# A change to a kernel

A Trainium2 kernel in Tile. Each change is traced through the code before it is run; then its result is given, and at the end why.

## The inputs

From the reference program:

~~~python
D_MODEL = 1024
BATCH = 1
SEQ = 256
DEPTH = 2
CHUNK = 64
N_A_LAYERS = max(1, DEPTH // 2)
N_B_LAYERS = DEPTH - N_A_LAYERS
GLA_HEADS = 4
GLA_DK = D_MODEL // 2 // GLA_HEADS
GLA_DV = D_MODEL // GLA_HEADS
GLA_GATE_RANK = 16
GLA_GATE_TAU = 16.0
GLA_HK = GLA_HEADS * GLA_DK
GLA_HV = GLA_HEADS * GLA_DV
GLA_IN = 2 * GLA_HK + 2 * GLA_HV + GLA_GATE_RANK
DIFF_HEADS = 8
DIFF_DH = D_MODEL // (2 * DIFF_HEADS)
DIFF_DV = 2 * DIFF_DH
DIFF_QK = DIFF_HEADS * DIFF_DH
Q_BLOCK = 128
REL_BUCKETS = 32
REL_MAX_DIST = 128
MOE_GROUPS = 4
MOE_EXPERTS_PER_GROUP = 4
MOE_EXPERTS = MOE_GROUPS * MOE_EXPERTS_PER_GROUP
MOE_TOPK = 2
MOE_FF = D_MODEL // 2
DEEPNORM_ALPHA = (2.0 * DEPTH) ** 0.25
DEEPNORM_BETA = (8.0 * DEPTH) ** -0.25
LN_EPS = 1e-5
NEG_INF = -1e30
D_CONV = 256
CONV_GROUPS = 4
CONV_WIDTH = 3
D_GMLP = 256
GMLP_HEADS = 4
GMLP_HEAD_DIM = D_GMLP // GMLP_HEADS
GMLP_CHUNK = 128
HEAD_DIM = 64
NSA_HEADS = 8
NSA_KV_HEADS = 2
NSA_GROUP = NSA_HEADS // NSA_KV_HEADS
def setup_inputs(seed=0):
    out = dict(first_inputs(seed))
    for name, value in second_inputs(seed + 1).items():
        if name != "x":
            out[name + "_2"] = value
    return out
def setup_inputs(seed=0):
    import zlib
    import numpy as np
    out = dict(_drawn_inputs(seed))
    spreads = {}
    factors = {'b_lam_k1': 8.0, 'b_lam_q2': 8.0, 'b_g_sub': 3.939, 'ck_b1_2': 2.935}
    for name, (base, spread) in spreads.items():
        noise = np.random.default_rng([zlib.crc32(name.encode()), seed]).standard_normal(out[name].shape)
        drawn = base * np.exp(spread * noise) if base else spread * noise
        out[name] = jnp.asarray(drawn.astype(out[name].dtype))
    for name, factor in factors.items():
        out[name] = (out[name] * factor).astype(out[name].dtype)
    return out
~~~

## The kernel

This version passes the check below. Parts that the changes do not touch are left out, as marked.

~~~python
import math
from contextlib import ExitStack
import concourse.bass as bass
import concourse.tile as tile
from concourse import mybir
from concourse.masks import make_identity
from concourse._compat import with_exitstack
F32 = mybir.dt.float32
F32R = mybir.dt.float32r
BF16 = mybir.dt.bfloat16
I32 = mybir.dt.int32
AF = mybir.ActivationFunctionType
# ... lines 13 to 16 left out
P = 128
T = 256
# ... lines 19 to 24 left out
UNIT = 2048
HL = 4
RAW = 5
# ... lines 28 to 37 left out
def block_kernel(ctx: ExitStack, tc: tile.TileContext, A: dict, out: bass.AP, stop=None, cap=CAP):
    nc = tc.nc
    V, S, G, PE = nc.vector, nc.scalar, nc.gpsimd, nc.tensor
# ... lines 41 to 51 left out
    def nm(s):
        uid[0] += 1
        return f"{s}_{uid[0]}"
# ... lines 55 to 58 left out
    def unit(sub=V):
        u = next_unit[0]
        next_unit[0] += 1
        if u == 0:
            r = first
        else:
            r = stream.tile([P, UNIT], F32, tag="raw", name=f"raw{u}", bufs=RAW)
            nc.sync.dma_start(r, A["wts"][u])
        hi = stream.tile([P, UNIT], F32R, tag="hi", name=f"hi{u}", bufs=HL)
        lo = stream.tile([P, UNIT], F32R, tag="lo", name=f"lo{u}", bufs=HL)
        for c in range(2):
            s = slice(c * UNIT // 2, (c + 1) * UNIT // 2)
            for ins in split(hi[:, s], lo[:, s], r[:, s], sub):
                queue_behind(ins)
        return hi, lo
# ... lines 74 to 80 left out
        PE.matmul(o, lh, rh, start=start, stop=False)
        PE.matmul(o, lh, rl, start=False, stop=False)
        return PE.matmul(o, ll, rh, start=False, stop=stop)
    def split(hi, lo, src, sub=V):
        return [S.copy(hi, src), sub.tensor_tensor(lo, src, hi, op=ALU.subtract)]
# ... lines 86 to 88 left out
    first = stream.tile([P, UNIT], F32, tag="raw", name="raw0", bufs=RAW)
    for q in range(2):
        nc.sync.dma_start(x32[:, q * 4:q * 4 + 4, :], A["xT"][:, q * 4:q * 4 + 4, :])
        nc.sync.dma_start(first[:, q * 1024:q * 1024 + 1024], A["wts"][0][:, q * 1024:q * 1024 + 1024])
# ... lines 93 to 104 left out
    V.tensor_scalar(upper, jp, 0.0, None, op0=ALU.is_gt)
# ... lines 106 to 108 left out
    V.tensor_scalar(lower64, jp, 0.0, None, op0=ALU.is_lt)
# ... lines 110 to 115 left out
    V.tensor_scalar(mask_ge, jp, 0.0, None, op0=ALU.is_ge)
# ... lines 117 to 120 left out
    for qb in range(2):
# ... lines 122 to 124 left out
    V.tensor_scalar(cmp_neg, cmp_end, 0.0, NEG, op0=ALU.is_gt, op1=ALU.mult)
    cmp_01 = const.tile([P, 2, 15], F32, name="cmp_01")
    V.tensor_scalar(cmp_01, cmp_end, 0.0, None, op0=ALU.is_le)
# ... lines 128 to 140 left out
        V.tensor_tensor_reduce(out, p, bias, scale=-1.0, scalar=3e38, op0=ALU.add, op1=ALU.min, accum_out=neg_max)
# ... lines 142 to 152 left out
    class LN:
# ... lines 154 to 164 left out
        def _rows(self, tb):
            r, accs = ax[:, tb, :], self.accs[tb]
            halves = [slice(h * 512, (h + 1) * 512) for h in range(2)]
# ... lines 168 to 178 left out
            first, second = [tc.issue_after(i.ins) for i in self.ahead] if self.ahead and tb == 0 else [ExitStack()] * 2
            with first:
# ... lines 181 to 189 left out
        def transposed(self, tb, r, put):
            for q in range(2):
# ... lines 192 to 195 left out
                last = put((slice(None), slice(q * 4, q * 4 + 4), slice(tb * P, tb * P + P)),
# ... lines 197 to 211 left out
    def mm_B(o, x, u, cb, between=None):
        wh, wl = u
        for k in range(NK):
            s = slice(k * 256 + cb * P, k * 256 + cb * P + P)
            last = mm3(o[:, :T], wh[:, s], wl[:, s], x[0][:, k, :], x[1][:, k, :], k == 0, k == NK - 1)
            if between:
                with tc.issue_after(last.ins):
                    between()
    def mm_A(o, x, u, tb, half=None, late=False):
        wh, wl = u
        ts_ = slice(tb * P, tb * P + P)
        n = 256 if half is None else 512
# ... lines 224 to 232 left out
    def out_proj(y, us, tb, accs, first=0, start=True, stop=True):
        ts_ = slice(tb * P, tb * P + P)
        for n, (wh, wl) in enumerate(us):
            order = [(kb, h, p) for kb in range(2) for h in range(2) for p in ((0, wh), (0, wl), (1, wh))]
# ... lines 237 to 240 left out
            for i, (kb, h, (part, w)) in enumerate(order):
                k = first + n * 2 + kb
                s = slice(kb * 1024 + h * 512, kb * 1024 + h * 512 + 512)
# ... lines 244 to 246 left out
    def rows_to_T(r, y, tb, k0, nk, tags):
        for q in range(0, nk, 4):
            n = min(4, nk - q)
# ... lines 250 to 252 left out
            sl = (slice(None), slice(k0 + q, k0 + q + n), slice(tb * P, tb * P + P))
            last = split(y[0][sl], y[1][sl], pt[:, :n * P].rearrange("p (a b) -> p a b", a=n))
        return last
    def gla():
        with ExitStack() as st:
# ... lines 258 to 260 left out
            for q in range(4):
                sl = (slice(None), slice(q * 2, q * 2 + 2), slice(None))
# ... lines 263 to 271 left out
            us = [unit(), unit()]
# ... lines 273 to 279 left out
            S.copy(lrT[0:16, :], pl[:16, :T])
            v = [c.tile([P, D], F32, tag=f"v{tb}", name=f"v{tb}") for tb in range(2)]
            def values(h):
                us = [unit(), unit()]
                po = [ps("ma"), ps("mb")]
                for half in range(2):
                    for tb in range(2):
                        mm_A(po[tb], x, us[half], tb, half)
                for tb in range(2):
                    S.copy(v[tb][:, h * 512:(h + 1) * 512], po[tb])
# ... lines 290 to 299 left out
            values(0)
# ... lines 301 to 316 left out
            values(1)
            scratch = rel_bias()
            qT = c.tile([P, 4, T], F32, name="qT")
            for i in range(2):
                u = unit()
                for cb in range(2):
                    o = ps(("ma", "mb")[cb])
                    mm_B(o, x, u, cb)
                    S.mul(qT[:, i * 2 + cb, :], o[:, :T], 128.0 ** -0.5)
# ... lines 326 to 333 left out
            ur = [unit() for _ in range(4)]
            prev = None
            po = {}
            def norm(tb):
                ss = tiny.tile([P, 4], F32, tag="ss", name=nm("ss"))
                rs = tiny.tile([P, 4], F32, tag="rs4", name=nm("rs4"))
                for h in range(4):
                    sl = slice((h % 2) * 256, (h % 2) * 256 + 256)
                    S.activation(y[:, tb, h * 256:(h + 1) * 256], po[tb][h // 2][:, sl], AF.Square, scale=1.0 / 16.0,
                                 accum_out=ss[:, h:h + 1])
                rsqrt(rs, ss, 4)
                V.tensor_tensor(sg[:, tb, :], sg[:, tb, :], gn, op=ALU.mult)
                for h in range(4):
                    sl = slice((h % 2) * 256, (h % 2) * 256 + 256)
# ... lines 348 to 351 left out
            def new_keys(tb):
                for hp in range(2):
                    pkv = [ps(("ma", "mb")[hp]) for _ in range(2)]
                    added[tb, hp] = pkv
                    for i in range(2):
                        h = hp * 2 + i
                        for half in range(2):
                            pt = slice(half * 64, half * 64 + 64)
# ... lines 360 to 370 left out
            def read(ch):
                tb, half = divmod(ch, 2)
                pt = slice(half * 64, half * 64 + 64)
# ... lines 374 to 391 left out
            def turn(tb):
                yT = [c.tile([P, NK, P], F32R, tag=t, name=nm("yT")) for t in (f"v{tb}", ("la", "kd")[tb])]
                yTs.append(yT)
# ... lines 395 to 398 left out
            us = [unit(), unit()]
# ... lines 400 to 404 left out
            us += [unit(), unit()]
            accs = []
            for tb in range(2):
                if tb:
                    turn(1)
                accs.append([ps("acc"), ps("acc")])
                out_proj(yTs[tb], us, 0, accs[tb])
            return LN(gb, accs), scratch, router
    def moe(layer, ln, wr, rb):
# ... lines 414 to 416 left out
        with ExitStack() as st:
# ... lines 418 to 455 left out
            def weigh(tb):
# ... lines 457 to 462 left out
                ge, gs, es, pr, tmp = t4("ge"), t1("gs"), t4("es"), t4("pr"), c.tile([P, 4, 4], F32, name=nm("tmp"))
# ... lines 464 to 467 left out
                emax, ss = t1("emax"), t1("es_s")
                V.reduce_max(emax, es, axis=AX)
                V.tensor_scalar(pr, es, emax, None, op0=ALU.subtract)
                for a, t in ((ge, gs), (pr, ss)):
# ... lines 472 to 474 left out
                V.tensor_scalar(pr, pr, ss, None, op0=ALU.mult)
                m1, m2, oh1, oh2, pr2 = t1("m1"), t1("m2"), t4("oh1"), t4("oh2"), t4("pr2")
                V.reduce_max(m1, pr, axis=AX)
                first_max(oh1, pr, m1)
                V.scalar_tensor_tensor(pr2, oh1, -2.0, pr, op0=ALU.mult, op1=ALU.add)
# ... lines 480 to 485 left out
                V.tensor_tensor(pr, pr, oh1, op=ALU.mult)
                V.tensor_scalar(pr, pr, gs, None, op0=ALU.mult)
                V.tensor_tensor(comb[:, tb], o[:, :, None].to_broadcast([P, 4, 4]),
                                pr[:, None, :].to_broadcast([P, 4, 4]), op=ALU.mult)
# ... lines 490 to 496 left out
            def group_PT(Pg, tag, bank="acc"):
# ... lines 498 to 501 left out
                S.copy(PT, p[:, :T])
                return PT
            def gather(Pg, rows, banks=("acc", "acc")):
                p = [ps(banks[h]) for h in range(2)]
                for h in range(2):
                    sl = slice(h * 512, (h + 1) * 512)
# ... lines 508 to 510 left out
                    (S.copy if h == 0 else V.tensor_copy)(rows[:, sl], p[h])
            def gathered_T(rows, put, banks=("acc", "acc")):
                for h in range(2):
# ... lines 514 to 517 left out
                    put(slice(h * 4, h * 4 + 4), pt.rearrange("p (a b) -> p a b", a=4))
            hidden_last = []
            def y_parts(yacc, yh, yl):
                for h in range(2):
                    sl = slice(h * 512, (h + 1) * 512)
# ... lines 523 to 527 left out
            def scatter(PT, yh, yl, banks=("acc", "acc")):
                res = []
                for tb in range(2):
                    res.append([ps(banks[h]) for h in range(2)])
                    for h in range(2):
                        sl = slice(h * 512, (h + 1) * 512)
# ... lines 534 to 536 left out
            def add(res):
                for tb in range(2):
                    for h in range(2):
                        sl = slice(h * 512, (h + 1) * 512)
# ... lines 541 to 552 left out
            def down(e, hh, hl, PT):
                if e % 4 == 0:
                    ycur[0] = [ps("acc"), ps("acc")]
                for n in range(2):
                    dh, dl = unit()
# ... lines 558 to 560 left out
                    for fb, half in order:
                        f = n * 2 + fb
                        s = slice(fb * 1024 + half * 512, fb * 1024 + half * 512 + 512)
                        mm3(ycur[0][half], hh[:, f, :], hl[:, f, :], dh[:, s], dl[:, s],
                            e % 4 == 0 and f == 0, e % 4 == 3 and f == 3)
                if e % 4 == 3 and PT is not None:
                    add(scatter(PT, *y_parts(ycur[0], *y_tile())))
            middle = []
            def GU(xg, tag, us=None):
                o = ps(tag)
                for half in range(2):
                    wh, wl = us[half] if us else unit()
# ... lines 573 to 595 left out
            u0 = [unit(G)]
# ... lines 597 to 601 left out
            for tb in range(2):
                with tc.high_priority(200):
# ... lines 604 to 606 left out
                    act = ln.transposed(tb, r, lambda sl, p: S.copy(xT[sl], p))
                    if tb:
# ... lines 609 to 612 left out
                        u0.append(unit())
                    lgs.append(logits(tb))
# ... lines 615 to 660 left out
            with tc.If(n_max > cap):
                for g in range(4):
# ... lines 663 to 675 left out
                    for e in range(g * 4, g * 4 + 4):
                        gu = []
                        for which in range(2):
# ... lines 679 to 684 left out
                            gu.append(o)
# ... lines 686 to 704 left out
    def rel_bias():
# ... lines 706 to 713 left out
        S.copy(rows, p[0:8, :384])
        S.dma_start(once, rows)
        S.dma_start(scratch, bass.AP(tensor=once.tensor, offset=once.offset, ap=[[0, P], [384, 8], [1, 384]]))
        return scratch
    def diff(scratch, ln):
        x, ln_step = ln_to_T(ln)
        with ExitStack() as st:
# ... lines 721 to 726 left out
            def proj_v(h, lead=None):
                us = [unit(), unit(G)]
                for tb in range(2):
# ... lines 730 to 732 left out
                    for half in range(2):
                        mm_A(o, x, us[half], tb, half, lead is not None and half == 0)
                    last = S.copy(v[:, tb, h * 512:(h + 1) * 512], o)
# ... lines 736 to 756 left out
            def proj_qk(i, j, cb, u):
                o = ps("acc")
                mm_B(o, x, u, cb)
                if i % 2 == 0:
                    S.mul(qk[j][:, i, cb, :], o[:, :T], 0.125)
                else:
                    copy = V.tensor_copy if (i, j) == (3, 1) else S.copy
                    copy(qk[j][:, i, cb, :], o[:, :T])
            held = {}
            def fill_qk(i, j, cb):
                if cb == 0:
                    held["u"] = unit()
                proj_qk(i, j, cb, held["u"])
            def fill_v(tb):
                if tb == 0:
                    held["v"] = [unit(), unit()]
                o = ps("acc")
                for half in range(2):
                    mm_A(o, x, held["v"][half], tb, half)
                S.copy(v[:, tb, 512:1024], o)
# ... lines 777 to 779 left out
            prs = {}
            def scores(hq, t, i):
                qb, first = t // 2, hq * 4 + t % 2
                nk = P * (qb + 1)
                hs = slice(t % 2 * 64, t % 2 * 64 + 64)
                if i == 0:
                    pr, sm = waiting[t].rearrange("p (a b) -> p a b", a=2), sums[t]
                else:
                    pr = w.tile([P, 2, 256], F32, tag="pr", name=nm("pr"), bufs=4)[:, :, :nk]
                    sm = tiny.tile([P, 2], F32, tag="sm", name=nm("sm"), bufs=4)
                mx = tiny.tile([P, 2], F32, tag="mx", name=nm("mx"), bufs=4)
                p = ps("ma")
                for o in range(2):
                    PE.matmul(p[:, o * nk:(o + 1) * nk], qk[hq][hs, 2 * i, o, qb * P:(qb + 1) * P],
                              qk[hq][hs, 2 * i + 1, o, :nk], start=True, stop=True)
                for o in range(2):
                    neg_scores(pr[:, o, :], mx[:, o:o + 1], p[:, o * nk:(o + 1) * nk], Tb[:, first + 2 * o, 256 - nk:])
                for o in range(2):
                    S.activation(pr[:, o, :], pr[:, o, :], AF.Exp, scale=-1.0, bias=mx[:, o:o + 1],
                                 accum_out=sm[:, o:o + 1])
                V.reciprocal(sm, sm)
                if i == 1:
                    V.tensor_scalar(sm, sm, lam, None, op0=ALU.mult)
                    for o in range(2):
                        act = S.activation(pr[:, o, :], pr[:, o, :], AF.Copy, scale=sm[:, o:o + 1])
                        last = V.scalar_tensor_tensor(pr[:, o, :], waiting[t].rearrange("p (a b) -> p a b", a=2)[:, o, :],
                                               sums[t][:, o:o + 1], pr[:, o, :], op0=ALU.mult, op1=ALU.subtract)
                    prs[hq, t] = pr
                    return [act, last]
            def weights_T(hq, t, bank="mb"):
                pr = prs.pop((hq, t))
                qb, first = t // 2, hq * 4 + t % 2
                pt = ps(bank)
                n = 2 * (qb + 1)
                for i in range(n):
                    last = PE.transpose(pt[:, i * P:(i + 1) * P],
                                        pr[:, i // (qb + 1), (i % (qb + 1)) * P:(i % (qb + 1) + 1) * P], ident)
                S.copy(wTs[:, first:first + 3:2, qb:qb + qb + 1, :],
                       pt[:, :n * P].rearrange("p (a b c) -> p a b c", a=2, b=qb + 1))
                return tc.issue_after(last.ins)
# ... lines 820 to 823 left out
            def values(hq, bank):
                p = [ps(bank), ps(bank)]
                for qb in range(2):
                    for i in range(4):
                        h = hq * 4 + i
                        for kb in range(qb + 1):
                            last = PE.matmul(p[qb][:, i * P:(i + 1) * P], wTs[:, h, qb + kb, :],
                                      v[:, kb, h * P:(h + 1) * P], start=kb == 0, stop=kb == qb)
                    ss = tiny.tile([P, 4], F32, tag="ss", name=nm("ss"))
                    rs = tiny.tile([P, 4], F32, tag="rs4", name=nm("rs4"))
                    for i in range(4):
                        S.activation(yh[hq][:, qb, i * P:(i + 1) * P], p[qb][:, i * P:(i + 1) * P], AF.Square,
                                     scale=128.0 ** -0.5, accum_out=ss[:, i:i + 1])
                    rsqrt(rs, ss, 4)
                    for i in range(4):
                        V.scalar_tensor_tensor(yh[hq][:, qb, i * P:(i + 1) * P], p[qb][:, i * P:(i + 1) * P],
                                               rs[:, i:i + 1], gsub, op0=ALU.mult, op1=ALU.mult)
                return tc.issue_after(last.ins)
            def values_T(hq):
                yT = c.tile([P, 2, 4, T], F32R, tag=f"qk{hq}", name=f"yT{hq}")
                yTs.append([yT[:, i] for i in range(2)])
# ... lines 845 to 847 left out
            for i in range(2):
                for cb in range(2):
                    fill_qk(i, 0, cb)
            for t in range(4):
                scores(0, t, 0)
                fill_qk(2 + t // 2, 0, t % 2)
            for t in range(4):
                scores(0, t, 1)
                fill_qk(t // 2, 1, t % 2)
                if t >= 1:
                    weights_T(0, t - 1)
            for t in range(4):
                scores(1, t, 0)
                fill_qk(2 + t // 2, 1, t % 2)
                if t == 0:
                    weights_T(0, 3)
            for t in range(4):
                scored = scores(1, t, 1)
                if t == 0:
                    values(0, "acc")
            fill_v(0)
            with tc.high_priority(100):
                values_T(0)
                weights_T(1, 0, "acc")
                after = weights_T(1, 1, "acc")
            with after:
                fill_v(1)
            accs = [[ps("acc"), ps("acc")] for _ in range(2)]
            us = [unit(), unit()]
            behind[:] = scored
            out_proj(yTs[0], us[:1], 0, accs[0], stop=False)
            with tc.high_priority(100):
                after = weights_T(1, 2)
            with after:
                out_proj(yTs[0], us[:1], 1, accs[1], stop=False)
                with tc.high_priority(100):
                    after = weights_T(1, 3)
            with after:
                out_proj(yTs[0], us[1:], 0, accs[0], 2, False, False)
                with tc.high_priority(100):
                    after = values(1, "ma")
            with after:
                out_proj(yTs[0], us[1:], 1, accs[1], 2, False, False)
                us = [unit(), unit()]
# ... lines 892 to 896 left out
    def ffn(ln):
        x, ln_step = ln_to_T(ln)
        with ExitStack() as st:
# ... lines 900 to 904 left out
            def down(f, hT, dw, tb):
                fb = f % 2
                for h in range(2):
                    s = slice(fb * 1024 + h * 512, fb * 1024 + h * 512 + 512)
                    mm3(accs[tb][h], hT[0][:, tb * P:(tb + 1) * P], hT[1][:, tb * P:(tb + 1) * P],
                        dw[0][:, s], dw[1][:, s], f == 0, f == nf - 1)
            def down_last(hTs, dw, tb):
                ts_ = slice(tb * P, tb * P + P)
                for h in range(2):
# ... lines 914 to 916 left out
                    for i, (fb, (a, b)) in enumerate(terms):
                        s = slice(fb * 1024 + h * 512, fb * 1024 + h * 512 + 512)
# ... lines 919 to 930 left out
            def rows_T(h, hTs, tb, tag):
                pt = ps(tag)
                ts_ = slice(tb * P, tb * P + P)
# ... lines 934 to 938 left out
            ug, uu = unit(), unit(G)
            hs = []
            for tb in range(2):
                ln_step(tb)
                hs.append(rows_gu(ug, uu, tb, True))
            gb = load_gb()
            accs = [[ps("acc") for _ in range(2)] for _ in range(2)]
            hTs = [h_pair(0), h_pair(1)]
            dw = unit()
# ... lines 948 to 950 left out
            for pair in range(1, FF_PAIRS - 1):
                ug, uu = unit(), unit()
                dw = None
                for fb in range(2):
                    f = pair * 2 + fb
                    pg, pu = ps("ma"), ps("mb")
                    mm_B(pg, x, ug, fb)
                    mm_B(pu, x, uu, fb)
# ... lines 959 to 964 left out
                    if dw is None:
                        dw = unit()
                    todo.append((f, hT, dw))
                    while len(todo) > 1:
                        a = todo.pop(0)
                        for tb in range(2):
                            down(*a, tb)
            ug, uu = unit(), unit()
            dw = unit()
            f = nf - 2
            hTs = [h_pair(f), h_pair(f + 1)]
            for tb in range(2):
                h = rows_gu(ug, uu, tb)
                while todo:
                    a = todo.pop(0)
# ... lines 980 to 985 left out
    def mixer(l, ln):
        x, ln_step = ln_to_T(ln)
        with ExitStack() as st:
# ... lines 989 to 991 left out
            for i in range(2):
                w1.append(base.tile([P, 16, P], F32, tag=("x32", "gb")[i], name=nm("w1")))
# ... lines 994 to 998 left out
            S.dma_start(wgl, A["gate_w"][l])
            glw2 = c.tile([P, 2, NK, P], F32R, tag="early", name="glw")
            glw = [glw2[:, i] for i in range(2)]
            for i in range(2):
                G.memset(glw[i][:, :, 24:].bitcast(F32), 0.0)
            gmb = c.tile([P, 2, 256], F32, name="gmb")
            row_bcast(S, gmb.rearrange("p a b -> p (a b)"), A["gmlp_ln"], l * 512, 512)
            wsT = c.tile([P, 4, P], F32, name="wsT")
            S.dma_start(wsT, A["gmlp_wT"][l])
            bsb = c.tile([P, 2, P], F32, name="bsb")
            for h in range(4):
                row_bcast(S, bsb[(h % 2) * 64:(h % 2) * 64 + 64, h // 2, :], A["gmlp_b"], (l * 4 + h) * P, P)
            tc.keep_in_program_order(S.dma_start(w1[0], A["cmp_w1"][l, 0]))
            vv = c.tile([P, 2, 256], F32, name="vv")
            vg = c.tile([P, 2, 256], F32, name="vg")
            uv, ug = unit(), unit(G)
            pgs = []
            for tb in range(2):
                ln_step(tb)
                o = ps("ma")
                mm_A(o, x, uv, tb, None, True)
                S.copy(vv[:, tb, :], o[:, :256])
                pgs.append(ps("mb"))
                mm_A(pgs[tb], x, ug, tb)
            for tb in range(2):
                queue_behind(S.activation(vg[:, tb, :], pgs[tb][:, :256], AF.Gelu_apprx_tanh))
            for ins in split(glw[0][:, :, 0:24], glw[1][:, :, 0:24], wgl):
                queue_behind(ins)
            queue_behind(V.tensor_tensor(wsT, wsT, mask_ge[:, None, :].to_broadcast([P, 4, P]), op=ALU.mult))
            S.dma_start(w1[1], A["cmp_w1"][l, 1])
            uc = unit()
            kxs = []
            for i in range(2):
                o = ps(("ma", "mb")[i])
                mm_B(o, x, uc, i)
                kx = w.tile([P, 16, 31], F32, tag="pr", name=nm("kx"), bufs=4)
                for par in range(2):
# ... lines 1036 to 1044 stand in the diff
            kh = c.tile([P, 2, 2, T], F32R, name="kh")
            kl = c.tile([P, 2, T], F32R, name="kl")
            qs = c.tile([P, 2, 4, T], F32R, name="qs")
            own = [slice(g * 64, g * 64 + 64) for g in range(2)]
            other = own[::-1]
            uu = unit()
            for i in range(2):
                o = ps("acc")
                mm_B(o, x, uu, i)
                S.activation(uT[:, i, :], o[:, :T], AF.Gelu_apprx_tanh)
            hc = []
            def hidden():
                for i in range(2):
                    p = ps(("ma", "mb")[i])
                    for lp in range(16):
                        PE.matmul(p[:, :31], w1[i][:, lp, :], kxs[i][:, lp, :], start=lp == 0, stop=lp == 15)
                        yield
                    b1 = tiny.tile([P, 1], F32, tag="b1", name=nm("b1"))
                    V.tensor_tensor(b1, p[:, 30:31], pcol[:, 32 + i:33 + i], op=ALU.add)
# ... lines 1064 to 1086 stand in the diff
                        og = o[own[g], :T]
# ... lines 1088 to 1096 stand in the diff
                mm3(p[:, :T], glw[0][:, k, :], glw[1][:, k, :], x[0][:, k, :], x[1][:, k, :], k == 0, k == NK - 1)
            gT = c.tile([32, T], F32, name="gT")
            S.activation(gT, p[0:32, :T], AF.Tanh, scale=0.5)
            p = ps("acc")
            for tb in range(2):
                PE.transpose(p[:, tb * 32:(tb + 1) * 32], gT[:, tb * P:(tb + 1) * P], ident[0:32, 0:32])
            V.tensor_scalar(gt.rearrange("p t h b -> p t (h b)"),
                            p[:, :64].rearrange("p (t e) -> p t e", t=2)[:, :, 0:24], 0.5, 0.5,
                            op0=ALU.mult, op1=ALU.add)
            for tb in range(2):
                bst = tiny.tile([P, 6], F32, tag="bst1", name=nm("bst1"))
                mv = tiny.tile([P, 2], F32, tag="mv", name=nm("mv"))
                rs = tiny.tile([P, 1], F32, tag="rstd", name=nm("rstd"))
                V.bn_stats(bst, vg[:, tb, :])
                V.bn_aggr(mv, bst)
                rsqrt(rs, mv[:, 1:2], 1)
                V.scalar_tensor_tensor(vg[:, tb, :], vg[:, tb, :], mv[:, 0:1], gmb[:, 0, :],
                                       op0=ALU.subtract, op1=ALU.mult)
                V.scalar_tensor_tensor(vg[:, tb, :], vg[:, tb, :], rs, gmb[:, 1, :], op0=ALU.mult, op1=ALU.add)
            kcT = c.tile([P, 30], F32, name="kcT")
            G.memset(kcT, 0.0)
            p = ps("ma")
            for g in range(2):
                PE.matmul(p[g * 64:(g + 1) * 64, 0:15], w2[:, 0, :], hc[0][:, g * 15:(g + 1) * 15], start=True, stop=True)
            for g in range(2):
                V.tensor_copy(kcT[g * 64:(g + 1) * 64, g * 15:(g + 1) * 15], p[g * 64:(g + 1) * 64, 0:15])
            vcb = c.tile([P, 2, 256], F32, name="vcb")
            G.memset(vcb, 0.0)
            p = ps("mb")
            for g in range(2):
                PE.matmul(p[0:15, g * 64:(g + 1) * 64], hc[1][:, g * 15:(g + 1) * 15], w2[:, 1, :], start=True, stop=True)
            for g in range(2):
# ... lines 1129 to 1135 stand in the diff
                if cb == 0:
                    held["u"] = unit()
                o = ps("acc")
                mm_B(o, x, held["u"], cb)
                S.copy(conv[i][:, cb, :], o[:, :T])
            def fill_gmlp():
                yb = c.tile([P, 2, T], F32, tag="qT", name="yb")
                for hp in range(2):
                    p = ps("acc")
                    for ch in range(2):
                        for i in range(2):
                            h = hp * 2 + i
                            PE.matmul(p[i * 64:(i + 1) * 64, ch * P:(ch + 1) * P], vg[:, ch, h * 64:(h + 1) * 64],
                                      wsT[:, h, :], start=True, stop=True)
                    V.tensor_tensor(yb[:, hp, :].rearrange("p (c q) -> p c q", c=2),
                                    p[:, :T].rearrange("p (c q) -> p c q", c=2),
# ... lines 1152 to 1158 stand in the diff
                cp = w.tile([P, 8, 32], F32, tag="cp", name=nm("cp"))
                G.memset(cp, 0.0)
                sc = w.tile([P, 8, 15], F32, tag="sc", name=nm("sc"))
                pc = ps("ma")
                for r in range(4):
                    PE.matmul(pc[:, r * 30:r * 30 + 30], qT[:, r, qb * P:(qb + 1) * P], kcT, start=True, stop=True)
                for g in range(2):
                    V.tensor_tensor(sc[:, g * 4:g * 4 + 4, :],
                                    pc[:, :120].rearrange("p (r g b) -> p r g b", r=4, g=2)[:, :, g, :],
                                    cmp_neg[:, qb, None, :].to_broadcast([P, 4, 15]), op=ALU.add)
                m8 = tiny.tile([P, 8], F32, tag="m8", name=nm("m8"))
                V.reduce_max(m8, sc, axis=AX)
                V.tensor_tensor(sc, sc, m8[:, :, None].to_broadcast([P, 8, 15]), op=ALU.subtract)
                S.activation(sc, sc, AF.Exp)
                s8 = tiny.tile([P, 8], F32, tag="s8", name=nm("s8"))
                V.reduce_sum(s8, sc, axis=AX)
                V.reciprocal(s8, s8)
                V.tensor_tensor(s8, s8, gt[:, qb, :, 0], op=ALU.mult)
                V.tensor_tensor(sc, sc, cmp_01[:, qb, None, :].to_broadcast([P, 8, 15]), op=ALU.mult)
                V.tensor_tensor(cp[:, :, 0:15], sc, s8[:, :, None].to_broadcast([P, 8, 15]), op=ALU.mult)
                return cp
            def cmp_T(cp):
                pt = ps("mb")
                for g in range(2):
                    PE.transpose(pt[:, g * P:(g + 1) * P], cp[:, g * 4:g * 4 + 4, :].rearrange("p a b -> p (a b)"), ident)
                cT = w.tile([P, 2, P], F32, tag="cT", name=nm("cT"))
# ... lines 1185 to 1205 stand in the diff
                    pr = w.tile([P, 512], F32, tag="pr", name=nm("pr"), bufs=4)
                    pr3 = pr.rearrange("p (a b) -> p a b", a=per)
                    for i in range(per):
                        neg_scores(pr3[:, i, :], mx[:, i:i + 1], p[g][:, i * nk:(i + 1) * nk],
                                   mask_causal[:, 256 - nk:])
                    for i in range(per):
                        S.activation(pr3[:, i, :], pr3[:, i, :], AF.Exp, scale=-1.0, bias=mx[:, i:i + 1],
# ... lines 1213 to 1247 stand in the diff
                with tc.high_priority(200):
                    if qb == 0:
                        split(mix["yT"][0][:, 4:, 0:P], mix["yT"][1][:, 4:, 0:P], oacc[0])
                    else:
                        t = c.tile([P, 2, 4, P], F32R, tag="early", name="last")
                        mix["last"] = [t[:, i] for i in range(2)]
                        behind[:] = split(t[:, 0], t[:, 1], oacc[1])
            def convolve():
                ha, ba, ca = conv
                V.tensor_tensor(ha, ha, ca, op=ALU.mult)
                ya = conv4[:, 3]
                for cb in range(2):
                    cw = lambda i: pcol[:, 34 + cb * 3 + i:35 + cb * 3 + i]
                    V.tensor_scalar(ya[:, cb, :], ha[:, cb, :], cw(2), None, op0=ALU.mult)
                    V.scalar_tensor_tensor(ya[:, cb, 1:], ha[:, cb, :T - 1], cw(1), ya[:, cb, 1:],
                                           op0=ALU.mult, op1=ALU.add)
                    V.scalar_tensor_tensor(ya[:, cb, 2:], ha[:, cb, :T - 2], cw(0), ya[:, cb, 2:],
                                           op0=ALU.mult, op1=ALU.add)
                V.tensor_tensor(ya, ya, ba, op=ALU.mult)
                yT = mix["yT"] = new_pair()
                split(yT[0][:, 0:2, :], yT[1][:, 0:2, :], ya)
                mix["us"] = [unit() for _ in range(4)]
            accs = [[None, None], [None, None]]
            def out_part(tb, h, k):
                if k == 0:
                    accs[tb][h] = ps("acc")
                wh, wl = mix["us"][k // 2]
                if tb == 1 and k >= 4:
                    y = [t[:, k - 4, :] for t in mix["last"]]
                else:
                    y = [t[:, k, tb * P:(tb + 1) * P] for t in mix["yT"]]
# ... lines 1279 to 1308 stand in the diff
            rows_out(1)
            for k in range(4):
                out_part(1, 1, k)
            for h in range(2):
                for k in range(4, NK):
                    out_part(1, h, k)
            return LN(gb, accs)
    def stop_here(name, ln):
        if stop == name:
            for tb in range(2):
                r = ln.rows(tb)
                nc.sync.dma_start(out[0, tb * P:(tb + 1) * P, :], r)
            raise Stop()
    try:
        ln, scratch, router = gla()
        stop_here("ln0", ln)
        ln = moe(0, ln, *router)
        check_stop("moe0")
        stop_here("ln1", ln)
        ln, router = diff(scratch, ln)
        stop_here("ln2", ln)
        ln = moe(1, ln, *router)
        check_stop("moe1")
        stop_here("ln3", ln)
        for l in range(2):
            ln = ffn(ln)
            stop_here(f"f1_{l}", ln)
            ln = mixer(l, ln)
            stop_here(f"mix_{l}", ln)
            ln = ffn(ln)
            stop_here(f"f2_{l}", ln)
        for tb in range(2):
            r = ln.rows(tb)
            for h in range(2):
                sl = slice(h * 512, (h + 1) * 512)
                (nc.sync, S)[h].dma_start(out[0, tb * P:(tb + 1) * P, sl], r[:, sl])
    except Stop:
        pass
def _layout(inputs):
# ... lines 1348 to 1362 left out
    def moe(l):
# ... lines 1364 to 1366 left out
        for e in range(16):
            units.extend([gw[e], uw[e]])
            if e:
                units.append(dw[e - 1])
        units.append(dw[15])
# ... lines 1372 to 1375 left out
    units.append(wv[0:2])
    for j in range(2):
        for p_ in parts:
            units.append(p_[j:j + 1])
    units += [wv[2:4], rows(g["b_w_out"][0])]
    moe(1)
    def ffn(n, l):
        gw, uw = cols(g[f"ffn{n}_gate_2"][l]), cols(g[f"ffn{n}_up_2"][l])
        dw = rows(g[f"ffn{n}_down_2"][l])
        units.append(np.stack([gw, uw, dw], 1).reshape(-1, P, UNIT))
    for l in range(2):
# ... lines 1387 to 1389 left out
        for s in (np.concatenate([w[:, 2176:2304], w[:, 2432:2560]], 1), w[:, 1024:1280],
# ... lines 1391 to 1393 left out
            units.append(cols(s))
        units.append(rows(g["w_out_2"][l]))
# ... lines 1396 to 1457 left out
~~~

## The check

Each version is built for the chip and then run in the instruction-level simulator with its race detector on. The run must end, and the outputs must be finite and agree with the reference within bounds. A version can fail by a data race, a semaphore race, a deadlock, NaN or inf, wrong values, a read of memory that it has not written, or a refusal by the build. The simulator fills memory that was never written with NaN and refuses most reads of bytes that still belong to an earlier tile. Tile gives a tile its slot at its first write; tiles of one tag take their slots in the order in which the code first writes them, while other ready work may be reordered; a deadlock over slots is found when the kernel is built.

## Change 1, to the kernel above

~~~diff
--- before.py
+++ after.py
@@ -1036,9 +1036,10 @@
                     for g in range(2):
                         s = o[g * 64:(g + 1) * 64, :T].rearrange("d (n lp two) -> d two lp n", two=2, lp=8)[:, par]
                         d = kx[par * 64:(par + 1) * 64, :, g * 15:g * 15 + 15]
+                        copy = S.copy if i else V.tensor_copy
                         with tc.high_priority(100):
-                            V.tensor_copy(d[:, 0:8, :], s[:, :, 0:15])
-                            S.copy(d[:, 8:16, :], s[:, :, 1:16])
+                            copy(d[:, 0:8, :], s[:, :, 0:15])
+                            copy(d[:, 8:16, :], s[:, :, 1:16])
                 V.tensor_copy(kx[:, :, 30:31], pcol[:, i * 16:(i + 1) * 16][:, :, None])
                 kxs.append(kx)
             uT = c.tile([P, 2, T], F32, name="uT")
@@ -1064,23 +1065,25 @@
                     hci = c.tile([P, 30], F32, name=f"hc{i}")
                     S.activation(hci, p[:, :30], AF.Gelu_apprx_tanh, bias=b1)
                     hc.append(hci)
+            held = {}
             hiding = hidden()
             between = lambda: next(hiding, None)
             uk = unit()
             for cb in range(2):
                 o = ps("acc")
-                mm_B(o, x, uk, cb)
+                mm_B(o, x, uk, cb, between)
                 for g in range(2):
                     og = o[own[g], :T]
                     S.copy(kh[own[g], g, cb, :], og)
                     V.tensor_tensor(kl[own[g], cb, :], og, kh[own[g], g, cb, :], op=ALU.subtract)
                     S.copy(kh[other[g], g, cb, :], og)
             qT = c.tile([P, 4, T], F32, tag="qT", name="qT")
-            def queries(i):
-                u = unit()
-                for cb in range(2):
+            def queries(i, cb):
+                if cb == 0:
+                    held["u"] = unit()
+                if True:
                     o = ps("acc")
-                    mm_B(o, x, u, cb, between)
+                    mm_B(o, x, held["u"], cb, between)
                     r = i * 2 + cb
                     S.mul(qT[:, r, :], o[:, :T], 0.125)
                     for g in range(2):
@@ -1088,9 +1091,9 @@
                         S.mul(qs[own[g], g, r, :], og, 0.125)
                         V.scalar_tensor_tensor(qs[other[g], g, r, :], og, 0.125, qs[own[g], g, r, :],
                                                op0=ALU.mult, op1=ALU.subtract)
-            queries(0)
+            for cb in range(2):
+                queries(0, cb)
             between()
-            queries(1)
             gt = c.tile([P, 2, 8, 3], F32, name="gt")
             p = ps("acc")
             for k in range(NK):
@@ -1129,7 +1132,6 @@
                 for r in range(4):
                     V.tensor_copy(vcb[r * 32:r * 32 + 15, g, r * 64:r * 64 + 64],
                                   p[0:15, g * 64:(g + 1) * 64])
-            held = {}
             conv4 = c.tile([P, 4, 2, T], F32, tag="early", name="conv")
             conv = [conv4[:, i] for i in range(3)]
             def fill_conv(i, cb):
@@ -1152,7 +1154,8 @@
                                     bsb[:, hp, None, :].to_broadcast([P, 2, P]), op=ALU.add)
                 V.tensor_tensor(yb, yb, uT, op=ALU.mult)
                 split(mix["yT"][0][:, 2:4, :], mix["yT"][1][:, 2:4, :], yb)
-            fills = [lambda i=i, cb=cb: fill_conv(i, cb) for i in range(3) for cb in range(2)]
+            fills = [lambda cb=cb: queries(1, cb) for cb in range(2)]
+            fills += [lambda i=i, cb=cb: fill_conv(i, cb) for i in range(3) for cb in range(2)]
             fills.append(fill_gmlp)
             cTs = []
             def cmp_scores(qb):
@@ -1185,21 +1188,21 @@
                 S.copy(cT.rearrange("p a b -> p (a b)"), pt[:, :T])
                 return cT
             pTs = base.tile([P, 4, 4, P], F32, tag="x32", name=nm("pT"))
-            steps = []
-            for qb in range(2):
-                per = 512 // (P * (qb + 1))
-                steps += [(qb, b, g, r0) for b in range(2) for r0 in range(0, 4, per) for g in range(2)]
+            steps = [(0, None, 0), (1, 0, 0), (0, None, 2), (1, 1, 0), (1, 0, 2), (1, 1, 2)]
             prs = {}
             def scores(n):
-                qb, b, _, r0 = steps[n]
+                qb, b, r0 = steps[n]
                 nk = P * (qb + 1)
-                per = 512 // nk
+                sets = range(2) if b is None else (b,)
+                per = 2 * len(sets)
                 p = [ps("ma"), ps("ma")]
-                for i in range(per):
+                for i in range(2):
                     for g in range(2):
+                        o = p[g].rearrange("p (i b k) -> p i b k", i=2, k=nk)[:, i]
+                        bs = slice(sets[0], sets[-1] + 1)
                         q = qs[:, g, r0 + i, qb * P:(qb + 1) * P]
-                        PE.matmul(p[g][:, i * nk:(i + 1) * nk], q, kh[:, g, b, :nk], start=True, stop=False)
-                        PE.matmul(p[g][:, i * nk:(i + 1) * nk], q[own[g]], kl[own[g], b, :nk], start=False, stop=True)
+                        PE.matmul(o, q, kh[:, g, bs, :nk], start=True, stop=False)
+                        PE.matmul(o, q[own[g]], kl[own[g], bs, :nk], start=False, stop=True)
                 for g in range(2):
                     ss = tiny.tile([P, 4], F32, tag="ssn", name=nm("ssn"), bufs=4)
                     mx = tiny.tile([P, 4], F32, tag="mx4", name=nm("mx4"), bufs=4)
@@ -1213,35 +1216,34 @@
                                      accum_out=ss[:, i:i + 1])
                     V.reciprocal(ss[:, :per], ss[:, :per])
                     h0 = g * 4 + r0
-                    V.tensor_tensor(ss[:, :per], ss[:, :per], gt[:, qb, h0:h0 + per, 1 + b], op=ALU.mult)
+                    s2 = ss[:, :per].rearrange("p (i b) -> p i b", i=2)
+                    V.tensor_tensor(s2, s2, gt[:, qb, h0:h0 + 2, 1 + sets[0]:2 + sets[-1]], op=ALU.mult)
                     V.tensor_tensor(pr3, pr3, ss[:, :per, None].to_broadcast([P, per, nk]), op=ALU.mult)
-                    prs[n + g] = pr
-            def weights_T(n):
-                pr = prs.pop(n)
+                    prs[n, g] = pr
+            def weights_T(n, g):
+                pr = prs.pop((n, g))
                 pt = ps("mb")
                 for i in range(4):
                     PE.transpose(pt[:, i * P:(i + 1) * P], pr[:, i * P:(i + 1) * P], ident)
-                pT = pTs[:, n % 4]
+                pT = pTs[:, n % 2 * 2 + g]
                 S.copy(pT.rearrange("p a b -> p (a b)"), pt)
-                prs["T", n] = pT
+                prs["T", n, g] = pT
             oacc = {}
-            def values(n):
-                qb, b, g, r0 = steps[n]
-                per = 512 // (P * (qb + 1))
-                pT = prs.pop(("T", n))
+            def values(n, g):
+                qb, b, r0 = steps[n]
+                pT = prs.pop(("T", n, g))
                 if qb not in oacc:
                     oacc[qb] = ps("acc").rearrange("p (a b) -> p a b", a=4)
                     for kb in range(4):
                         PE.matmul(oacc[qb][:, kb, :], vcb[:, kb // 2, kb % 2 * P:kb % 2 * P + P], cTs[qb][:, kb // 2, :],
                                   start=kb == 0, stop=False, skip_group_check=True)
-                fin = n + 1 == len(steps) or steps[n + 1][0] != qb
-                heads = pT.rearrange("p (i k) q -> p i k q", k=qb + 1)
-                first = g * 2 + r0 // 2
-                for odd in range(2):
-                    for kb in range(qb + 1):
-                        PE.matmul(oacc[qb][odd * 64:odd * 64 + 64, first:first + per // 2, :],
-                                  vv[:, kb, b * P + g * 64:b * P + g * 64 + 64], heads[:, odd::2, kb, :],
-                                  start=False, stop=fin and odd == 1 and kb == qb, skip_group_check=True)
+                fin = g == 1 and all(t[0] != qb for t in steps[n + 1:])
+                for i in range(2):
+                    for j in range(2):
+                        kb, bs = (0, j) if b is None else (j, b)
+                        PE.matmul(oacc[qb][i * 64:i * 64 + 64, g * 2 + r0 // 2, :],
+                                  vv[:, kb, bs * P + g * 64:bs * P + g * 64 + 64], pT[:, i * 2 + j, :],
+                                  start=False, stop=fin and i + j == 2, skip_group_check=True)
             gb = load_gb()
             mix = {}
             def rows_out(qb):
@@ -1279,30 +1281,30 @@
                 s = slice(k % 2 * 1024 + h * 512, k % 2 * 1024 + h * 512 + 512)
                 mm3(accs[tb][h], y[0], y[1], wh[:, s], wl[:, s], k == 0, k == NK - 1)
             parts = [(0, h, k) for k in range(NK) for h in range(2)] + [(1, 0, k) for k in range(4)]
-            cps = [cmp_scores(0)]
-            NP = len(steps) // 2
+            cps = []
+            NP = len(steps)
             for m in range(NP + 2):
                 if m < NP:
-                    scores(2 * m)
-                if m == 1:
-                    cps.append(cmp_scores(1))
+                    scores(m)
+                if m in (1, 2):
+                    cps.append(cmp_scores(m - 1))
                 for _ in range(2):
                     if fills:
                         fills.pop(0)()
-                    elif m > 3:
+                    elif m > 4:
                         for _ in range(4):
                             if parts:
                                 out_part(*parts.pop(0))
-                if m in (0, 2):
-                    cTs.append(cmp_T(cps[m // 2]))
+                if m in (2, 3):
+                    cTs.append(cmp_T(cps[m - 2]))
                 for g in range(2):
                     if 1 <= m <= NP:
-                        weights_T(2 * m - 2 + g)
+                        weights_T(m - 1, g)
                     if m >= 2:
-                        values(2 * m - 4 + g)
-                if m == 2:
+                        values(m - 2, g)
+                if m == 3:
                     convolve()
-                if m == 3:
+                if m == 4:
                     rows_out(0)
             while parts:
                 out_part(*parts.pop(0))
~~~

### Trace

1. Hunks, in order.
   - The `kx` copies now take one engine per `i`: VectorE for 0, ScalarE for 1.
   - `held = {}` moves up. `between` is also given to the `uk` projection. `queries` takes `(i, cb)` and keeps its unit in `held`. `queries(1)` leaves the straight-line code.
   - `fills` gets two `queries(1, cb)` entries in front.
   - `steps` becomes six entries covering both `g`. `scores` writes `[i, b, k]` views of two "ma" banks.
   - `weights_T` and `values` take `(n, g)`. `pTs` slots become `n % 2 * 2 + g`, and the `oacc` matmuls become four per call.
   - The loop moves `cmp_scores`, `cmp_T`, `convolve`, `rows_out(0)` and `out_part` by about one trip.

2. `kx` copies. `copy = S.copy if i else V.tensor_copy` is evaluated before its calls, so no late binding arises. Source is PSUM and destination is SBUF, both allowed to the two engines. The halves `0:8` and `8:16` still fill all 16, and column 30 is filled by the unchanged VectorE copy.

3. Is `hidden()` exhausted before `kcT` reads `hc[0]`? It yields 16 times per `i`, so 32 times. Call 17 finishes `hc0` and starts bank "mb"; call 33 finishes `hc1`. `uk` makes 2 × 8 = 16 calls, `queries(0, 0..1)` another 16, and the bare `between()` is the 33rd. Both `hc` tiles exist, so it closes by exact count. `w1` shares tags "x32" and "gb" with `pTs` and `gb`, and their first writes come later in the code than those reads. Both `w1` loads are issued and `kxs` is full before `uk`.

4. `held`. `queries(0, 0)` sets `held["u"]`, `queries(0, 1)` uses it. At m=0 the two `queries(1, ·)` fills run back to back, then each `fill_conv` pair. Unit order stays uk, q0, q1, conv 0..2, then the four of `convolve`, the same as before, so the weight stream still lines up.

5. Are `qs` and `qT` rows written before they are read? `scores(0)` runs at m=0 before the fills, with `(0, None, 0)`: rows 0 and 1, from `queries(0)`. m=1 is `(1, 0, 0)`, rows 0 and 1. m=2 is `(0, None, 2)`, rows 2 and 3, written at m=0. The compressed scores read all four `qT` rows at m=1 and m=2. Every read follows its write.

6. Tag "qT" is reused by `yb` in `fill_gmlp`. There are 2 + 6 + 1 = 9 fills: m=0 queries, m=1..3 conv, m=4 gmlp. The last `qT` read is at m=2, so `yb` does not wait for a later reader. `mix["yT"]` is made by `convolve` at m=3, after the last conv fill in that trip and before gmlp. Tag "early": `glw` is last read before the loop, conv begins at m=1, and `last` comes in `rows_out(1)`.

7. Score shapes. For b None, nk=128, `p (i b k)` with i=2 gives b=2; `o` is [128, 2, 128] and `kh[:, g, 0:2, :128]` matches. For b=1, nk=256, b=1, and `kh[:, g, 1:2, :256]` matches. Each output is 256 fp32 in one 2 KiB bank. `start=True` for i=1 clears the bank's bits, but i=0's pair in that bank is already issued and TensorE completes matmuls in order, so no open partial sum is lost. `q[own[g]]` and `kl[own[g], bs]` share their 64 partitions.

8. Softmax scale. With per=4, `pr3` index is i*2+b, and `s2` [P,2,2] meets `gt[:, qb, h0:h0+2, 1:3]`. With per=2, `s2` [P,2,1] meets `1:2` or `2:3`. The mask slice depends on nk only, exactly as in the old code for both b.

9. Transposes and values. Chunk i*2+j of `pr` is head i with b=j at qb 0, or key block j at qb 1. `kb, bs = (0, j) if b is None else (j, b)` agrees. The old output place was half `odd` and column `g*2 + r0//2 + i//2`; the new one is half i and column `g*2 + r0//2`, with r0 in {0, 2}. Same heads. All (qb, b, r0) combinations occur once.

10. Accumulation. The first `vcb` matmul has `start` and M=128, so it clears all four quadrants of the bank; its three followers set the other columns. Every value matmul then adds on set bits, as the Trainium skill's PSUM page describes. `fin` holds at n=2 for qb 0 and n=5 for qb 1, g=1, i=j=1: the last matmul. `rows_out(0)` at m=4 follows `values(2, 1)` of that same trip.

11. Could `cp` deadlock? Now `cmp_scores(1)` at m=2 writes the second `cp` before `cmp_T(cps[0])` reads the first. Two slots are enough, and the default of pool `w` is left out. The old loop settles it: `cT`, also without `bufs`, was written a second time at m=2 by `cmp_T(cps[1])`, before `values(0)` in that trip first read `cTs[0]`. One slot would have deadlocked that passing build, so `w` defaults to at least two. New `cT` order: first at m=2, read at m=2; second at m=3, read by `values(1, ·)` at m=3.

12. Other slots. `pr` with bufs=4: two new at trip m beside two from m-1, freed by `weights_T(m-1, ·)`. `pTs`: at m the writer uses pair (m-1)%2, the reader pair (m-2)%2, and Tile orders the next overwrite. "acc", which `ffn` shows holding four: `oacc[0]` m=2..4, `oacc[1]` m=3..7. Fills need one transient at a time. From m=5, `accs[0][0]`, `accs[0][1]` and later `accs[1][0]` join `oacc[1]`: four. `accs[1][1]` follows `rows_out(1)`, which frees `oacc[1]`.

13. `out_part` begins at m=5, since `m > 4`. Its tb=0 reads of k 2..3 come from gmlp at m=4, and k 4..7 from `rows_out(0)` at m=4. The 20 parts go 8, 8, 4 over m=5..7. `parts` for tb=1 stop at k=3, so no unwritten `mix["last"]` is touched.

14. Weighing. No fault follows from the printed lines. The riskiest new access is the second `cp` beside the first, closed by the old `cTs.append(cmp_T(cps[m // 2]))` standing before `values` at m=2. What remains is the builder's scheduling of unseen helpers such as `queue_behind`. The forecast is that the version passes.

Verdict before the run: it passes the check (chance of passing: 90 in 100).

### Result

The version passed the check.

## Why change 1 passed

A near version read memory that it had not written, or went out of bounds:

~~~text
RuntimeError: Attempt to read data for sbuf tensor qT_12746 (id: 2142) accessed memory that's potentially conflicting with
  - h_1151_8650 (line 649, id: 1456)
~~~

From that version to this one:

~~~diff
--- before.py
+++ after.py
@@ -1287,6 +1287,6 @@
                 if m < NP:
                     scores(m)
-                if m < 2:
-                    cps.append(cmp_scores(m))
+                if m in (1, 2):
+                    cps.append(cmp_scores(m - 1))
                 for _ in range(2):
                     if fills:
@@ -1296,6 +1296,6 @@
                             if parts:
                                 out_part(*parts.pop(0))
-                if m in (1, 2):
-                    cTs.append(cmp_T(cps[m - 1]))
+                if m in (2, 3):
+                    cTs.append(cmp_T(cps[m - 2]))
                 for g in range(2):
                     if 1 <= m <= NP:
~~~

The easiest place to break is the compressed scores. `queries(1, cb)` has moved into `fills`, so `qT` rows 2 and 3 (`r = i * 2 + cb`) are written only when trip m=0 pops its two fills. `scores(0)` needs just `qs` rows 0 and 1, since its step is `(0, None, 0)`. `cmp_scores` differs: `for r in range(4)` reads every row of `qT`.

The line that keeps it right is `if m in (1, 2): cps.append(cmp_scores(m - 1))`, so the first call comes a trip after the fills.

The near version had `if m < 2: cps.append(cmp_scores(m))`, placed before the fills of trip 0. Its message names a read of `qT_12746` whose bytes potentially conflict with the earlier tile `h_1151_8650`; likely the reader is the matmul on `qT[:, r, ...]` for r=2 or 3, as the message does not print the instruction. Reordering cannot help: a read placed before the write in the code has no write to depend on, and here the later write has to wait for that read.

The deciding rule, that most reads of bytes still belonging to an earlier tile are refused, comes from the check's text and the message. The later `cmp_T` trips are not what prevents this fault: with `cmp_scores(0)` at m=1, `cmp_T(cps[0])` could follow in the same trip (not run).

On a chip. No chip run of this version is shown, and a pass in the simulator leaves that open.

The trace in hindsight. Step 5 decided it: it sets the row writes of m=0 against compressed reads at m=1 and m=2, which is exactly where the near version differs. Recounted and agreeing: 16 + 16 + 1 = 33 calls of `between`, 9 fills, 20 parts as 8, 8, 4, and four "acc" tiles at most.

Step 11 rests on a left-out pool default. Its "One slot would have deadlocked that passing build" is not proved, because the values matmuls might be scheduled ahead of the waiting second `cT` copy. Step 14 therefore ranks `cp` as riskiest on weak ground, above the `qT` read. The pass settles that this build finds no slot deadlock. Step 3 leans on the left-out `load_gb` for tag "gb".

To carry over. When a producer moves from straight-line code into a list of deferred fills, find the trip that pops it and check that each consumer of all its rows, not just of the first rows, is called after that pop.
